# A change to a kernel

A Trainium2 kernel in raw Bass. Each change is traced through the code before it is run; then its result is given, and at the end why.

## The inputs

From the reference program:

~~~python
D_MODEL = 1024
BATCH = 1
SEQ = 512
DEPTH = 4
DEC_BATCH = 1
DEC_SEQ = 256
PAST_LEN = 128
N_MIXERS = 3
N_RWKV = (DEPTH + 2) // 3
N_HYENA = (DEPTH + 1) // 3
N_CONV = DEPTH // 3
WIDTH = D_MODEL
RMS_EPS = 1e-6
LN_EPS = 1e-5
RWKV_HEAD_SIZE = 64
RWKV_HEADS = WIDTH // RWKV_HEAD_SIZE
DECAY_LORA = 64
ICLR_LORA = 64
N_SHIFT_GROUPS = 6
RWKV_COLS = (WIDTH, WIDTH, WIDTH, WIDTH, 2 * DECAY_LORA, 2 * ICLR_LORA)
RWKV_SPLITS = [WIDTH, 2 * WIDTH, 3 * WIDTH, 4 * WIDTH, 4 * WIDTH + 2 * DECAY_LORA]
GN_EPS = 64e-5
HYENA_ORDER = 2
HYENA_SHORT = 3
POS_EMB = 33
POS_BANDS = (POS_EMB - 1) // 2
FILTER_HIDDEN = 64
FILTER_MID_LAYERS = 2
FAST_DECAY_PCT = 0.3
SLOW_DECAY_PCT = 1.5
DECAY_TARGET = 1e-2
CONV_WIDTH = 31
kernel_name = 'hybrid_rwkv7_hyena_conformer_encoder'
~~~

The reference program's inputs, by name, type and shape:

~~~text
x_prompt: float32 [1, 512, 1024]
x_sample: float32 [1, 256, 1024]
c_prompt: float32 [1, 1024]
c_sample: float32 [1, 1024]
norm_g: float32 [4, 1024]
mod_w: float32 [4, 1024, 3072]
mod_b: float32 [4, 3072]
rw_w_in: float32 [2, 1024, 4352]
rw_mu: float32 [2, 6, 1024]
rw_w0: float32 [2, 2, 1024]
rw_w2: float32 [2, 2, 64, 1024]
rw_a0: float32 [2, 2, 1024]
rw_a2: float32 [2, 2, 64, 1024]
rw_k_k: float32 [2, 1024]
rw_k_a: float32 [2, 1024]
rw_r_k: float32 [2, 16, 64]
rw_gn_w: float32 [2, 1024]
rw_gn_b: float32 [2, 1024]
rw_w_out: float32 [2, 1024, 1024]
hy_w_in: float32 [1, 1024, 4096]
hy_short_w: float32 [1, 3, 3072]
hy_short_b: float32 [1, 3072]
hy_f_w1: float32 [1, 33, 64]
hy_f_b1: float32 [1, 64]
hy_f_w_mid: float32 [1, 2, 64, 64]
hy_f_b_mid: float32 [1, 2, 64]
hy_f_freq: float32 [1, 3, 64]
hy_f_w_out: float32 [1, 64, 4096]
hy_f_decay: float32 [1, 4, 1024]
hy_bias: float32 [1, 2, 1024]
hy_w_out: float32 [1, 1024, 1024]
cf_w_in: float32 [1, 1024, 3072]
cf_dw_w: float32 [1, 31, 1024]
cf_dw_b: float32 [1, 1024]
cf_ln_g: float32 [1, 1024]
cf_ln_b: float32 [1, 1024]
cf_w_out: float32 [1, 1024, 1024]
final_g: float32 [1024]
~~~

## The kernel

This version passes the check below. Parts that the changes do not touch are left out, as marked.

~~~python
from contextlib import ExitStack
import numpy as np
import concourse.bass as bass
from concourse import mybir
F32 = mybir.dt.float32
BF16 = mybir.dt.bfloat16
I32 = mybir.dt.int32
ALU = mybir.AluOpType
ACT = mybir.ActivationFunctionType
D = 1024
P = 128
KT = D // P
LP, LS = 512, 256
T = LP + LS
HALF = T // 2
DEPTH = 4
STREAMS = ((0, LP), (LP, LS))
RMS_EPS, LN_EPS, GN_EPS = 1e-6, 1e-5, 64e-5
HEAD = 64
CH = 64
GC = 4
GT = CH * GC
NBF, NREF = 2, 3
E_HALF = float(np.exp(-0.5))
GROUPS = ((0, 0, True, 0), (1, 1, True, 1), (2, 0, True, 2), (2, 1, True, 2), (1, 0, False, 0), (0, 1, False, 1))
GROUP_ORDER = ("packA", "rhs0", "sa0", "ab", "packR", "p0", "score", "modA", "rhs1", "L", "sa1", "z1", "p1", "x0", "mask0", "lora", "u0", "rhs2",
               "decay0", "x1", "mask1", "sa2", "u1", "mask2", "decay1", "p2", "x2", "decay2", "bt", "u2", "modB", "rhs3", "decay3", "V", "x3",
               "rate0", "sa3", "exp", "u3", "rate1", "x4", "p3", "u4")
HEAD_ORDER = ("q", "rhs0", "bonus", "k0", "sa0", "k1", "lora", "p0", "k2", "decay0", "rhs1", "k3",
# ... lines 30 to 32 left out
EARLY = ("lora", "decay0", "decay1", "decay2", "decay3", "exp", "rate0", "rate1")
MOD_TILES = {"modA": ((0, 0), (0, 1), (0, 2), (1, 0), (1, 1), (1, 2)), "modB": ((2, 0), (2, 1), (2, 2))}
MOD_PAIR = 3
POS_EMB = 33
CONV = 31
NV_CF = CONV + 3
NV_HY = 14
NV_RW = 9
RW_VEC = {n: i for i, n in enumerate(("w0f", "w0b", "a0f", "a0b", "k_k", "k_a", "r_k", "gn_w", "gn_b"))}
class Chain:
    def __init__(self, eng, sem, per):
        self.eng, self.sem, self.per = eng, sem, per
        self.base, self.n, self.var, self.ps = 0, 0, None, 0
    def value(self, n):
        return self.base + n if self.var is None else self.var + (self.base + n)
    def mark(self, ins):
        self.n += 1
        ins.then_inc(self.sem, 1)
        return self.n
    def wait(self, n):
        self.eng.wait_ge(self.sem, self.value(n))
    def link(self, ins):
        self.wait(self.mark(ins))
    def loop(self, name, count):
        return _ChainLoop(self, name, count)
class _ChainLoop:
    def __init__(self, chain, name, count):
        self.c, self.name, self.count = chain, name, count
    def __enter__(self):
        c = self.c
        c.base += c.n
        c.n = 0
        self.fori = c.eng.Fori(0, self.count)
        i = self.fori.__enter__()
        self.per = c.per[self.name]
        c.var = i * self.per
        return i
    def __exit__(self, *a):
        c = self.c
        c.var = None
        self.fori.__exit__(*a)
        assert a[0] is not None or c.n == self.per, (self.name, c.n, self.per)
        c.base += c.n * self.count
        c.n = 0
PER = {"act": {"gate": 0}, "dve": {"mod": 0, "gate": 0, "pair": 263, "hy": 82, "cf": 64, "out": 0}}
def trunk_program(nc, a, out, layers=(0, 1, 2, 3)):
    ctx = ExitStack()
    def sb(name, shape, dt=F32):
        return ctx.enter_context(nc.sbuf_tensor(name, shape, dt))
    def sem(name):
        return ctx.enter_context(nc.semaphore(name))
    with ctx:
        BX = sb("BX", [P, KT, T])
        BH = sb("BH", [P, KT, T])
        BD = sb("BD", [P, KT, T])
        BY = sb("BY", [P, KT, T])
        NSLOT = 4
        W = sb("W", [P, NSLOT, KT, P])
        MOD = sb("MOD", [P, DEPTH * 24, 2])
        CT = sb("CT", [P, KT, 2])
        CE = sb("CE", [P, KT, 2])
        NG = sb("NG", [P, (DEPTH + 1) * KT])
        MB = sb("MB", [P, DEPTH * 24])
        GS = sb("GS", [P, KT, 2])
        SQ = sb("SQ", [P, 2, T])
        TT = SQ
        YA = sb("YA", [P, T])
        RS = YA
        XO = SQ
        K1 = sb("K1", [P, 4, P])
        ID, MEAN, HSUM = K1[:, 0, :], K1[:, 1, :], K1[:, 2, :]
        IDB = sb("IDB", [P, P], BF16)
        MSC = sb("MSC", [P, 2, 2, CH])
        MRB = sb("MRB", [P, 2, 2, CH])
        MAB = sb("MAB", [P, 2, 2, CH])
        MST = sb("MST", [P, 2, GT])
        VRW = sb("VRW", [P, 2, KT, NV_RW])
        MU = sb("MU", [P, 2, 6, KT])
        EPSV = sb("EPSV", [P, 3])
        alone = ExitStack()
        def own(name, shape, dt=F32):
            return alone.enter_context(nc.sbuf_tensor(name, shape, dt))
        W2Z = own("W2Z", [P, 2, 2, P])
        TW = own("TW", [P, 2, T])
        VEC = own("VEC", [P, NV_RW + 5])
        KB, RB, VB, KK = (own(n, [P, T]) for n in ("KB", "RB", "VB", "KK"))
        KDS = own("KDS", [P, T])
        LT = own("LT", [P, 2, GT])
        LW, CS, CMM, CML, AA, KD = (own(n, [P, GT]) for n in ("LW", "CS", "CMM", "CML", "AA", "KD"))
        EX = own("EX", [P, 3, GT])
        GIN, GSC = own("GIN", [P, 8]), own("GSC", [P, 3, 8])
        AR = own("AR", [P, 2, GC, 2, 2, CH])
        BK = own("BK", [P, 2, GC, 3, CH])
        RBS = own("RBS", [P, 2, GC, 2, CH])
        PV = own("PV", [P, 2, GC, 2, CH])
        SV = own("SV", [P, 2, GC, 2, CH])
        BT = own("BT", [P, 2, GC, 2, CH])
        DN = EX[:, 0:2, :].rearrange("p a (b x) -> p (a b) x", b=2)
        LN = own("LN", [P, GC, P])
        LNB, L1B, RBF, ZB = (own(n, [P, GC, P], BF16) for n in ("LNB", "L1B", "RBF", "ZB"))
        Z = own("Z", [P, 2, GC, P])
        VG = own("VG", [P, 2])
        RHS, PS = own("RHS", [P, CH]), own("PS", [P, CH])
        CAR = own("CAR", [P, 3, CH])
        alone.close()
        PADW = (CONV - 1) // 2
        CU = own("CU", [P, T + 4 * PADW])
        CV = own("CV", [P, NV_CF])
        CVA = own("CVA", [P, KT, NV_CF])
        CACC = own("CACC", [P, 2, T])
# ... lines 143 to 147 left out
        DNQ = own("DNQ", [P, P])
        HZ = own("HZ", [P, 2, T])
        HWF = own("HWF", [P, 3, HEAD])
        HB = own("HB", [P, 6])
        HTW = own("HTW", [P, 6])
        HKW = own("HKW", [P, 6])
        HFW, HDE = own("HFW", [P, 4, P]), own("HDE", [P, 4, P])
        HVA, HV = own("HVA", [P, KT, NV_HY]), own("HV", [P, NV_HY])
        HU = own("HU", [P, T + 4])
        HX = own("HX", [P, 3, T])
        HT = own("HT", [P, 6, P])
        HSA = own("HSA", [P, 6, P])
        HQA, HQB = own("HQA", [P, 6, P]), own("HQB", [P, 6, P])
        HTM = own("HTM", [P, 6, P])
        HNR = own("HNR", [P, 2, 2, P])
        HKX = own("HKX", [P, 2, 2, P])
        alone.close()
        HF = BX[:, :, :].rearrange("p k t -> p (k t)")[:, 0:6 * 512].rearrange("p (n x) -> p n x", n=6)
        HA = BX[:, :, :].rearrange("p k t -> p (k t)")[:, 3072:6144].rearrange("p (n x) -> p n x", n=6)
        bd = BD[:, :, :].rearrange("p k t -> p (k t)")
        HFS, HFD = (bd[:, o:o + 1536].rearrange("p (n o c) -> p n o c", n=6, o=2) for o in (0, 1536))
        HKR, HKS = (bd[:, o:o + 1536].rearrange("p (n o c) -> p n o c", n=6, o=2) for o in (3072, 4608))
        banks = [ctx.enter_context(nc.psum_tensor(f"bank{i}", [P, 512], F32)) for i in range(8)]
        PJ = banks[0:2]
        SC = banks[2:4]
        IV, IU, SQB, YB = banks[4:8]
# ... lines 174 to 176 left out
        pj_full = [sem(f"pj_full{h}") for h in range(2)]
        pj_free = [sem(f"pj_free{h}") for h in range(2)]
        sc_ready, ce_ready = sem("sc_ready"), sem("ce_ready")
        mod_full, mod_free = sem("mod_full"), sem("mod_free")
        sq_ready, sq_used = sem("sq_ready"), sem("sq_used")
        h_ready, hn_done = sem("h_ready"), sem("hn_done")
        y_ready = sem("y_ready")
        xo_in = [sem(f"xo_in{b}") for b in range(2)]
        x_out = sem("x_out")
# ... lines 186 to 207 left out
        plan = {}
        def phase(key, rounds, slots, products):
            nonlocal prod
            plan[key] = (tuple(ring), prod)
            for s in slots:
                ring[s] += rounds
            prod += products
        NMOD = 1 if layers[0] % 3 == 0 else DEPTH
# ... lines 216 to 218 left out
        for l in layers:
# ... lines 220 to 226 left out
            if l % 3 == 1:
                phase((l, "hy"), 8, range(4), 8 * 4)
            if l % 3 == 2:
                phase((l, "cf"), 8, range(3), 8 * 3)
                phase((l, "ln"), 0, (), 2)
            phase((l, "out"), 2, range(4), 8)
        phase(("final", "norm"), 0, (), 1)
        NRM = {l: n for n, l in enumerate(list(layers) + ["final"])}
        RW = {l: n for n, l in enumerate([l for l in layers if l % 3 == 0])}
        NI = NBF + NREF
        def tok(h):
            return slice(h * HALF, h * HALF + HALF)
        def pj(h):
            return PJ[h][:, 0:HALF]
        H2 = ((slice(0, 64), 0), (slice(64, 128), 1))
        def with_mods(l):
            return NMOD == 1 and l == layers[0]
        def pair_steps(first, last):
            for step in HEAD_ORDER:
                ahead = step in EARLY or (step[0] in "krv" and step[:3] not in ("rhs", "var"))
                if ahead and not last:
                    yield step, True
                elif not ahead and not first:
                    yield step, False
        NB = (IV, IU)
        N2, Z2 = 2 * NI, 2 * NREF
        def half2(ap):
            return ap[:, 0:2 * P].rearrange("p (c x) -> p c x", c=2)
        def order(d):
            return range(GC) if d == 0 else range(GC - 1, -1, -1)
        def bc(ap, n, at=1):
            return ap.unsqueeze(at).to_broadcast([ap.shape[0]] + list(ap.shape[1:at]) + [n] + list(ap.shape[at:]))
        cfv_ready, cf_tanh, cu_zero, cf_conv, ln_sq = (sem(n) for n in ("cfv_ready", "cf_tanh", "cu_zero", "cf_conv", "ln_sq"))
        ln_c, ln_t, ln_r = sem("ln_c"), sem("ln_t"), sem("ln_r")
# ... lines 261 to 263 left out
        HPE = ("filter", "norm", "spectrum", "v_time", "u0", "y0", "z_time", "u1", "y1")
        HDV = ("decay", "v", "windowed", "sides", "x1", "kernel", "x2", "q0", "z0", "q1", "y")
        HAC = ("window", "v_time", "z_time")
        def at(eng, sem_, names, j, name):
            eng.wait_ge(sem_, j * len(names) + (names.index(name) + 1))
        HY_CONST = ((DC5, "dc5"), (DS5, "ds5"), (DC2, "dc2"), (DS2, "ds2"), (DP5, "dp5"), (DP2, "dp2"), (DI5, "di5"), (DI2, "di2"),
                    (DNQ, "dnq"), (HZ[:, 0, :], "hz"), (HWF, "hwf"), (HB, "hb"), (HTW, "htw"), (HKW, "hkw"), (HVA, "hyv"))
        block = ctx.enter_context(nc.Block())
        NTL = ((0, 4, LP), (4, 2, LS))
# ... lines 273 to 275 left out
            def one(j, first):
                for s, grp in enumerate((2, 0, 1, 3)):
                    load(s, cols(a["hy_w_in"][0], j + grp * KT), free[s] if first else (pj_full[1], j * 4 + (base + s - 3)))
                if not first:
                    at(sp, hy_pe, HPE, j - 1, "filter")
                else:
                    sp.wait_ge(mlp_arg, 1)
                sp.dma_start(HFW[0:HEAD, :, :], a["hy_f_w_out"][0].rearrange("r (x c) -> r x c", x=4)[:, :, bass.ds(j * P, P)]).then_inc(hyp_ready, 16)
                if not first:
                    at(sp, hy_act, HAC, j - 1, "window")
                sp.dma_start(HDE[:, :, :], dec[:, bass.ds(j * P, P)].partition_broadcast(P)).then_inc(hyd_ready, 16)
# ... lines 287 to 292 left out
        def _(sp):
# ... lines 294 to 299 left out
            def cols(w, j):
                return w[:, bass.ds(j * P, P)].rearrange("(k p) c -> p k c", p=P)
            free = [None] * NSLOT
            def load(s, src, after):
                if after is not None:
                    sp.wait_ge(*after)
                sp.dma_start(W[:, s, :, :], src).then_inc(w_ready[s], 16)
            def tiles(key, rounds, source):
                base = plan[key][1]
                slots = 2 if key[1] == "lora" else 4
                user = (lambda i, s: (w_used[s], i + base)) if key[1] == "mod" else (lambda i, s: (pj_full[1], i * 4 + (base + s - 3)))
                for s in range(slots):
                    load(s, source(0, s), free[s])
                if rounds > 1:
                    with sp.Fori(1, rounds) as i:
                        for s in range(slots):
                            load(s, source(i, s), user(i, s))
                for s in range(slots):
                    free[s] = user(rounds, s)
            for l in range(NMOD):
                tiles((l, "mod"), 6, lambda i, s: cols(a["mod_w"][l], i * 4 + s))
            for l in layers:
                if l % 3 == 0:
# ... lines 323 to 327 left out
                    def mods(sp, j, first):
                        n = MOD_PAIR * (DEPTH - 1)
                        tiles_ = [MOD_TILES[step][g] for g in range(6) for step in ("modA", "modB") if g < len(MOD_TILES[step])]
                        for i, (m, t) in enumerate(tiles_):
                            load(3, cols(a["mod_w"][m + 1], j * MOD_PAIR + t), free[3] if first and i == 0 else (mod_used, j * n + i))
                    def pair(j, first):
                        for s, grp in enumerate((1, 0, 2)):
                            load(s, cols(win, j + grp * KT), free[s] if first else (pj_full[1], j * 3 + (base + s - 2)))
                        if not first:
                            sp.wait_ge(lo_full, j * 6 + rw * KT * 6)
                        else:
                            sp.wait_ge(w2_zero, 2 * rw + 2)
                        for d in range(2):
                            for m, name in enumerate(("rw_w2", "rw_a2")):
                                sp.dma_start(W2Z[d * 64:(d + 1) * 64, d, m, :],
                                             a[name][inst, d][:, bass.ds(j * P, P)]).then_inc(w2_ready, 16)
                    pair(0, True)
                    if with_mods(l):
# ... lines 346 to 355 left out
                if l % 3 == 2:
                    wout = a["cf_w_out"][0]
                    base = plan[(l, "cf")][1]
                    def cf(j, first):
                        for s, grp in enumerate((1, 0, 2)):
                            load(s, cols(a["cf_w_in"][0], j + grp * KT), free[s] if first else (pj_full[1], j * 3 + (base + s - 2)))
                    sp.wait_ge(h_ready, KT * (NRM[l] + 1))
                    sp.dma_start(CVA[:, :, :], a["cfv"]).then_inc(cfv_ready, 16)
                    cf(0, True)
                    with sp.Fori(1, KT) as j:
                        cf(j, False)
                    for s in range(3):
                        free[s] = (pj_full[1], (KT - 1) * 3 + base + s + 1)
                if l % 3 == 1:
                    wout = a["hy_w_out"][0]
                    sp.wait_ge(h_ready, KT * (NRM[l] + 1))
                    for dst, src in HY_CONST:
                        sp.dma_start(dst[:], a[src]).then_inc(hyc_ready, 16)
# ... lines 374 to 500 left out
        def pe_between(pe, J, first, last, pb, wb, mods):
            N = J if first else J + 1
# ... lines 503 to 532 left out
        def pe_pair(pe, J, last, pb, wb, mods):
            for g in range(6):
                for step in GROUP_ORDER:
                    if step[:-1] in ("rhs", "sa", "p"):
                        if g:
                            pe_chunk(pe, J, g - 1, step, mods)
                    elif step[:3] == "mod":
                        if mods:
                            pe_mod(pe, J, g, step, wb)
                    elif step in EARLY:
                        if g < 5:
                            pe_group(pe, J, g + 1, step, pb)
                    else:
                        pe_group(pe, J, g, step, pb)
            pe_between(pe, J, False, last, pb, wb, mods)
        def pe_hyena(pe, l, product, weights, done):
# ... lines 549 to 559 left out
            def at_(sem_, names, j, name):
                at(pe, sem_, names, j, name)
            def project(j, s, halves=(0, 1)):
                weights((l, "hy"), s, j)
                for h in halves:
                    pe.wait_ge(pj_free[h], j * 4 + (base + s + 1))
                    for k in range(KT):
                        mm = pe.matmul(pj(h), W[:, s, k, :], BH[:, k, tok(h)], start=(k == 0), stop=(k == KT - 1))
                    mm.then_inc(pj_full[h], 1)
            def time_major(src, j, step):
                for n in range(6):
                    b, o = (banks[6], n) if n < 4 else (banks[7], n - 4)
                    mm = pe.transpose(b[:, o * P:(o + 1) * P], src[:, n * P:(n + 1) * P], ID)
                mm.then_inc(hy_pe, 1)
            def forward(j):
                for n0, nt, ln in NTL:
                    DC, DS, DP = (DC5, DS5, DP5) if nt == 4 else (DC2, DS2, DP2)
                    for side in range(2):
                        for kt in range(nt):
                            o = (banks[2 + side][:, kt * P:(kt + 1) * P] if nt == 4 else
                                 banks[4][:, (side * 2 + kt) * P:(side * 2 + kt + 1) * P])
                            for t in range(nt):
                                lhs = DC[:, t, kt * P:(kt + 1) * P] if side == 0 else (DP[:, t, :] if kt == 0 else DS[:, t, kt * P:(kt + 1) * P])
                                mm = pe.matmul(o, lhs, HT[:, n0 + t, :], start=(t == 0), stop=(t == nt - 1))
                mm.then_inc(hy_pe, 1)
            def inverse(j):
                for n0, nt, ln in NTL:
                    DC, DS, DI = (DC5, DS5, DI5) if nt == 4 else (DC2, DS2, DI2)
                    o = banks[5 if nt == 4 else 6][:, 0:ln]
                    for kt in range(nt):
                        pe.matmul(o, HQA[:, n0 + kt, :], DC[:, kt, :], start=(kt == 0), stop=False)
                        mm = pe.matmul(o, HQB[:, n0 + kt, :], DI[:, :] if kt == 0 else DS[:, kt, :], start=False, stop=(kt == nt - 1))
                mm.then_inc(hy_pe, 1)
            def tile(j, last):
# ... lines 594 to 607 left out
                for n0, nt, ln in NTL:
                    DC, DS = (DC5, DS5) if nt == 4 else (DC2, DS2)
# ... lines 610 to 642 left out
        def _(pe):
            pe.sem_inc(sq_used, 2)
            pe.sem_inc(seq_done, 2)
            def product(n, lhs, rhs, nk, wait_k=None):
                for h in range(2):
                    pe.wait_ge(pj_free[h], n + 1)
                    for k in range(nk):
                        mm = pe.matmul(pj(h), lhs(k), rhs(k, h), start=(k == 0), stop=(k == nk - 1))
                    if h == 0:
                        mm.then_inc(pj_full[h], 1)
                return mm
# ... lines 654 to 661 left out
            def norm(l):
                n, prods = NRM[l], plan[(l, "norm")][1]
                if n == 0:
                    pe.wait_ge(const_ready, 160)
                for k in range(KT):
                    pe.wait_ge(sq_ready, n * KT + k + 1)
                    for h in range(2):
                        if k == 0:
                            pe.wait_ge(pj_free[h], prods + 1)
                        mm = pe.matmul(pj(h), MEAN, SQ[:, k % 2, tok(h)], start=(k == 0), stop=(k == KT - 1))
                    mm.then_inc(sq_used, 1)
                pe.wait_ge(sq_used, n * KT + KT + 2)
                pe.sem_inc(pj_full[0], 1)
                pe.sem_inc(pj_full[1], 1)
            def weights(key, s, i):
                pe.wait_ge(w_ready[s], i * 16 + (plan[key][0][s] * 16 + 16))
            def done(mm, s):
                mm.then_inc(pj_full[1], 1)
            for l in layers:
# ... lines 681 to 703 left out
                    pe_pair(pe, J0 + KT - 1, True, pb, wb, mods)
                if l % 3 == 2:
                    pe.wait_ge(h_ready, KT * (NRM[l] + 1))
                    base = plan[(l, "cf")][1]
                    with pe.Fori(0, KT) as j:
                        for s in range(3):
                            weights((l, "cf"), s, j)
                            done(product(j * 3 + (base + s), lambda k: W[:, s, k, :], lambda k, h: BH[:, k, tok(h)], KT), s)
                    base = plan[(l, "ln")][1]
                    pe.wait_ge(cf_conv, KT)
                    product(base, lambda k: MEAN, lambda k, h: BD[:, k, tok(h)], KT).then_inc(pj_full[1], 1)
                    for h in range(2):
                        pe.wait_ge(pj_free[h], base + 2)
# ... lines 717 to 815 left out
        def act_between(act, J, first, last, pb):
            N = J if first else J + 1
# ... lines 818 to 846 left out
        def act_pair(act, J, last, pb):
            for g in range(6):
                for step in GROUP_ORDER:
                    if step[:-1] in ("rhs", "sa", "p"):
                        if g:
                            act_chunk(act, J, g - 1, step)
                    elif step in EARLY:
                        if g < 5:
                            act_group(act, J, g + 1, step)
                    else:
                        act_group(act, J, g, step)
            act_between(act, J, False, last, pb)
        def act_hyena(act, l):
# ... lines 860 to 863 left out
            def padded(j, s):
                for h in range(2):
                    act.wait_ge(pj_full[h], j * 4 + (base + s + 1))
                    segs = ((0, HALF, 1),) if h == 0 else ((HALF, LP, 1), (LP, T, 3))
                    for t0, t1, o in segs:
                        ins = act.copy(HU[:, o + t0:o + t1], PJ[h][:, t0 - h * HALF:t1 - h * HALF])
                    ins.then_inc(pj_free[h], 1)
            def time_copy(j, step):
                at(act, hy_pe, HPE, j, step)
                act.copy(HT[:, 0:4, :], banks[6][:, :].rearrange("p (n c) -> p n c", n=4))
                act.copy(HT[:, 4:6, :], banks[7][:, 0:2 * P].rearrange("p (n c) -> p n c", n=2)).then_inc(hy_act, 1)
            with act.Fori(0, KT) as j:
# ... lines 876 to 885 left out
                for h in range(2):
                    act.wait_ge(pj_full[h], j * 4 + (base + 4))
                    act.activation(TT[:, 0, tok(h)], pj(h), ACT.Tanh, scale=0.5).then_inc(hy_g, 1)
                time_copy(j, "z_time")
        @block.scalar
        def _(act):
            C = Chain(act, act_c, PER["act"])
            for h in range(2):
                act.sem_inc(pj_free[h], 1)
            act.sem_inc(var_rt, 1)
            act.sem_inc(bt_read, 1)
            act.wait_ge(c_ready, 16)
            C.link(act.activation(CE[:, :, :], CT[:, :, :], ACT.Tanh, scale=0.5))
            act.sem_inc(ce_ready, 1)
            def norm(l):
                n, pn = NRM[l], plan[(l, "norm")][1]
                for k in range(KT):
                    if n == 0:
                        act.wait_ge(x_ready, 16 * KT)
                        if k == 0:
                            act.wait_ge(const_ready, 160)
                    elif k == 0:
                        for h in range(2):
                            act.wait_ge(pj_free[h], pn + 1)
                    act.wait_ge(sq_used, n * KT + k + 1)
                    act.activation(SQ[:, k % 2, :], BX[:, k, :], ACT.Square).then_inc(sq_ready, 1)
                if n:
                    act.wait_ge(hn_done, n)
                for h in range(2):
                    act.wait_ge(pj_full[h], pn + 1)
                    ins = act.activation(RS[:, tok(h)], pj(h), ACT.Sqrt, bias=EPSV[:, 0:1])
                    ins.then_inc(pj_free[h], 1)
            for l in layers:
                norm(l)
                if l % 3 == 0:
                    rw = RW[l]
                    base = plan[(l, "gate")][1]
                    with C.loop("gate", 2) as i:
                        for s in range(4):
                            for h in range(2):
                                act.wait_ge(pj_full[h], i * 4 + (base + s + 1))
                                act.wait_ge(pj_free[h], i * 4 + (base + s))
                                act.activation(TT[:, s % 2, tok(h)], pj(h), ACT.Tanh, scale=0.5).then_inc(g_tanh[h], 1)
                    base = plan[(l, "lora")][1]
                    for s in range(2):
                        for h in range(2):
                            act.wait_ge(pj_full[h], base + s + 1)
                            ins = act.activation(TW[:, s, tok(h)], pj(h), ACT.Tanh if s == 0 else ACT.Copy)
                            ins.then_inc(pj_free[h], 1)
# ... lines 935 to 943 left out
                if l % 3 == 2:
                    base = plan[(l, "cf")][1]
                    with act.Fori(0, KT) as j:
                        for n2, s in ((0, 0), (1, 2)):
                            for h in range(2):
                                act.wait_ge(pj_full[h], j * 3 + (base + s + 1))
                                act.wait_ge(pj_free[h], j * 3 + (base + s - 1) + (0 if s else 1))
                                ins = act.activation(TT[:, n2, tok(h)], pj(h), ACT.Tanh, scale=0.5)
                                ins.then_inc(pj_free[h] if s == 0 else cf_tanh, 1)
                    base = plan[(l, "ln")][1]
                    act.wait_ge(ln_c, 1)
                    for k in range(KT):
                        if k >= 2:
                            act.wait_ge(ln_r, k - 1)
                        act.activation(SQ[:, k % 2, :], BD[:, k, :], ACT.Square).then_inc(ln_sq, 1)
                    for h in range(2):
                        act.wait_ge(pj_full[h], base + 2)
                        act.activation(RS[:, tok(h)], pj(h), ACT.Sqrt, bias=EPSV[:, 2:3]).then_inc(pj_free[h], 1)
                    for k in range(KT):
                        act.wait_ge(ln_t, k + 1)
                        act.activation(TT[:, k % 2, :], BD[:, k, :], ACT.Tanh, scale=0.5).then_inc(cf_tanh, 1)
                if l % 3 == 1:
                    act_hyena(act, l)
# ... lines 967 to 969 left out
            for k in range(KT):
                act.wait_ge(h_ready, n * KT + k + 1)
                act.dma_start(out[k * P:(k + 1) * P, :], BH[:, k, :]).then_inc(x_out, 16)
            act.wait_ge(x_out, 16 * KT * (n + 1))
        def out_dve(v, C, l):
# ... lines 975 to 991 left out
        def dve_between(v, C, l, J, j, first, last, pb):
            inst, mods = l // 3, with_mods(l)
            N, n = (J, j) if first else (J + 1, j + 1)
            V = lambda n: VEC[:, RW_VEC[n]:RW_VEC[n] + 1]
# ... lines 996 to 1045 left out
        def dve_vectors(v, C, inst, n):
            src = VRW[:, inst, n, :] if type(n) is int else VRW[:, inst, bass.ds(n, 1), :].squeeze(1)
            C.link(v.tensor_copy(VEC[:, 0:NV_RW], src))
            C.mark(v.tensor_scalar(VEC[:, NV_RW:NV_RW + 4], VEC[:, 0:4], 0.5, None, ALU.mult))
            C.link(v.tensor_scalar(VEC[:, NV_RW + 4:NV_RW + 5], VEC[:, RW_VEC["k_a"]:RW_VEC["k_a"] + 1], -1.0, 1.0, ALU.mult, ALU.add))
            v.sem_inc(vec_ready, 1)
# ... lines 1052 to 1104 left out
        def dve_group(v, C, J, g, step, seen):
# ... lines 1106 to 1109 left out
            V = lambda n: VEC[:, RW_VEC[n]:RW_VEC[n] + 1]
# ... lines 1111 to 1194 left out
                        v.wait_ge(z_ready, q * Z2 + 2 * (r - NBF - 1) + f + 1)
                    v.tensor_tensor(z, z, half2(NB[f]), ALU.add).then_inc(z_ready, 1)
        def dve_conformer(v, C, l):
            base = plan[(l, "cf")][1]
            v.wait_ge(cfv_ready, 16)
            C.link(v.memset(CU[:, :], 0.0))
            starts = (PADW, LP + 3 * PADW)
            with C.loop("cf", KT) as j:
                C.link(v.tensor_copy(CV[:, :], CVA[:, bass.ds(j, 1), :].squeeze(1)))
                for h in range(2):
                    v.wait_ge(pj_free[h], j * 3 + (base + 2))
                    v.wait_ge(pj_full[h], j * 3 + (base + 2))
                    segs = ((0, HALF, 0),) if h == 0 else ((HALF, LP, 0), (LP, T, 1))
                    for t0, t1, st in segs:
                        o = starts[st] + t0 - STREAMS[st][0]
                        ins = v.scalar_tensor_tensor(CU[:, o:o + t1 - t0], TT[:, 0, t0:t1], 1.0, PJ[h][:, t0 - h * HALF:t1 - h * HALF],
                                                     ALU.add, ALU.mult)
                    ins.then_inc(pj_free[h], 1)
                for h in range(2):
                    v.wait_ge(cf_tanh, j * 2 + h + 1)
                    ins = v.scalar_tensor_tensor(BY[:, bass.ds(j, 1), tok(h)].squeeze(1), TT[:, 1, tok(h)], 1.0, pj(h), ALU.add, ALU.mult)
                    ins.then_inc(pj_free[h], 1)
                for h in range(2):
                    v.wait_ge(pj_free[h], j * 3 + (base + 4))
                last = {}
                for tap in range(CONV):
                    for st, (t0, ln) in enumerate(STREAMS):
                        src = CU[:, starts[st] - PADW + tap:starts[st] - PADW + tap + ln]
                        dst = CACC[:, 0, t0:t0 + ln]
                        w = CV[:, tap:tap + 1]
                        if tap == 0:
                            ins = v.tensor_scalar(dst, src, w, None, ALU.mult)
                        else:
                            C.wait(last[st])
                            ins = v.scalar_tensor_tensor(dst, src, w, dst, ALU.mult, ALU.add)
                        last[st] = C.mark(ins)
                C.wait(last[1])
                C.link(v.tensor_scalar(BD[:, bass.ds(j, 1), :].squeeze(1), CACC[:, 0, :], 0.5, CV[:, CONV:CONV + 1], ALU.mult, ALU.add))
                v.sem_inc(cf_conv, 1)
            base = plan[(l, "ln")][1]
            for h in range(2):
                v.wait_ge(pj_full[h], base + 1)
                v.tensor_tensor(BD[:, :, tok(h)], BD[:, :, tok(h)], bc(pj(h), KT), ALU.subtract).then_inc(pj_free[h], 1)
            for h in range(2):
                v.wait_ge(pj_free[h], base + 2)
            v.sem_inc(ln_c, 1)
            for h in range(2):
                v.wait_ge(pj_free[h], base + 3)
            C.link(v.reciprocal(RS[:, :], RS[:, :]))
            t = [C.mark(v.tensor_tensor(BD[:, k, :], BD[:, k, :], RS[:, :], ALU.mult)) for k in range(KT)]
            for k in range(KT):
                C.wait(t[k])
                C.link(v.tensor_scalar(BD[:, k, :], BD[:, k, :], CVA[:, k, CONV + 1:CONV + 2], CVA[:, k, CONV + 2:CONV + 3], ALU.mult, ALU.add))
                v.sem_inc(ln_t, 1)
                v.wait_ge(cf_tanh, KT * 2 + k + 1)
                C.link(v.scalar_tensor_tensor(TT[:, k % 2, :], TT[:, k % 2, :], 1.0, BD[:, k, :], ALU.add, ALU.mult))
                C.link(v.scalar_tensor_tensor(BY[:, k, :], TT[:, k % 2, :], 0.25, BY[:, k, :], ALU.mult, ALU.mult))
                v.sem_inc(y_ready, 1)
        def dve_hyena(v, C, l):
# ... lines 1254 to 1262 left out
            for i in range(3):
                v.wait_ge(mlp_full, i + 1)
                z = HZ[0:HEAD, (i + 1) % 2, :]
                for b, (n0, nt, ln) in enumerate(NTL):
                    t = C.mark(v.tensor_scalar(z[:, n0 * P:n0 * P + ln], SC[b][0:HEAD, 0:ln], HB[0:HEAD, i:i + 1], HB[0:HEAD, 3 + i:4 + i], ALU.add, ALU.mult))
                C.wait(t)
                r = RS[0:HEAD, :]
                C.link(v.tensor_scalar(r, z, float(1 / (2 * np.pi)), magic, ALU.mult, ALU.add))
# ... lines 1271 to 1306 left out
            def gated(j, o, step, x):
                at(v, hy_pe, HPE, j, step)
                for b, (t0, ln) in enumerate(STREAMS):
                    t = C.mark(v.scalar_tensor_tensor(HX[:, 2, t0:t0 + ln], HX[:, 2, t0:t0 + ln], HV[:, 12 + o:13 + o], banks[5 + b][:, 0:ln],
                                                      ALU.mult, ALU.add))
                C.wait(t)
                C.link(v.tensor_tensor(HX[:, 2, :], HX[:, 2, :], x, ALU.mult))
            with C.loop("hy", KT) as j:
# ... lines 1315 to 1356 left out
                for h in range(2):
                    v.wait_ge(hy_g, j * 2 + h + 1)
                    v.scalar_tensor_tensor(BY[:, bass.ds(j, 1), tok(h)].squeeze(1), TT[:, 0, tok(h)], 1.0, pj(h), ALU.add, ALU.mult).then_inc(pj_free[h], 1)
                for h in range(2):
                    v.wait_ge(pj_free[h], j * 4 + (base + 5))
# ... lines 1362 to 1368 left out
        def _(v):
            C = Chain(v, dve_c, PER["dve"])
            v.sem_inc(mod_free, 1)
            v.sem_inc(ir_ready, 1)
            v.sem_inc(y_read, 1)
            v.wait_ge(c_ready, 16)
            v.wait_ge(ce_ready, 1)
            C.link(v.scalar_tensor_tensor(CE[:, :, :], CE[:, :, :], 1.0, CT[:, :, :], ALU.add, ALU.mult))
            v.tensor_scalar(CT[:, :, :], CE[:, :, :], 0.5, None, ALU.mult).then_inc(sc_ready, 1)
            v.wait_ge(const_ready, 160)
            C.link(v.tensor_copy(IDB[:, :], ID))
# ... lines 1380 to 1386 left out
            def norm(l):
                n = NRM[l]
                ll = l if l != "final" else DEPTH
                if l != "final":
                    ng = NG[:, l * KT:(l + 1) * KT]
                    C.link(v.tensor_scalar(GS[:, :, :], MOD[:, l * 24 + KT:l * 24 + 2 * KT, :], 1.0, None, ALU.add))
                    C.link(v.tensor_tensor(GS[:, :, :], GS[:, :, :], ng.unsqueeze(2).to_broadcast([P, KT, 2]), ALU.mult))
                for h in range(2):
                    v.wait_ge(pj_free[h], plan[(l, "norm")][1] + 2)
                C.link(v.reciprocal(RS[:, :], RS[:, :]))
                for k in range(KT):
                    t = C.mark(v.tensor_tensor(BD[:, k, :], BX[:, k, :], RS[:, :], ALU.mult))
                    if k == KT - 1:
                        C.wait(t)
                for k in range(KT):
                    if l == "final":
                        ins = v.tensor_scalar(BH[:, k, :], BD[:, k, :], NG[:, DEPTH * KT + k:DEPTH * KT + k + 1], None, ALU.mult)
                    else:
                        for s, (t0, ln) in enumerate(STREAMS):
                            ins = v.tensor_scalar(BH[:, k, t0:t0 + ln], BD[:, k, t0:t0 + ln], GS[:, k, s:s + 1],
                                                  MOD[:, l * 24 + k, s:s + 1], ALU.mult, ALU.add)
                    t = C.mark(ins)
                C.wait(t)
                v.sem_inc(h_ready, KT)
                v.sem_inc(hn_done, 1)
            def lerp(dst, l, i):
                inst = l // 3
                for k in range(KT):
                    t = C.mark(v.scalar_tensor_tensor(dst[:, k, :], BD[:, k, :], MU[:, inst, i, k:k + 1], BH[:, k, :], ALU.mult, ALU.add))
                C.wait(t)
            for l in layers:
                norm(l)
                if l % 3 == 0:
                    rw, inst = RW[l], l // 3
                    for t0, ln in STREAMS:
                        C.mark(v.tensor_tensor(BD[:, :, t0 + 1:t0 + ln - 1], BH[:, :, t0:t0 + ln - 2], BH[:, :, t0 + 2:t0 + ln], ALU.add))
                        C.mark(v.tensor_copy(BD[:, :, t0:t0 + 1], BH[:, :, t0 + 1:t0 + 2]))
                        t = C.mark(v.tensor_copy(BD[:, :, t0 + ln - 1:t0 + ln], BH[:, :, t0 + ln - 2:t0 + ln - 1]))
                    C.wait(t)
                    C.link(v.scalar_tensor_tensor(BD[:, :, :], BD[:, :, :], 0.5, BH[:, :, :], ALU.mult, ALU.subtract))
                    lerp(BX, l, 3)
# ... lines 1428 to 1438 left out
                    for s, i in ((0, 4), (1, 5)):
                        for h in range(2):
                            v.wait_ge(pj_full[h], plan[(l, "lora")][1] + s)
                        lerp(BX, l, i)
                        v.sem_inc(lerp_ready, 1)
                    for h in range(2):
                        v.wait_ge(pj_full[h], plan[(l, "lora")][1] + 2)
                    lerp(BX, l, 0)
                    for k in range(KT):
                        C.link(v.scalar_tensor_tensor(YA[:, :], BD[:, k, :], MU[:, inst, 1, k:k + 1], BH[:, k, :], ALU.mult, ALU.add))
                        C.link(v.scalar_tensor_tensor(BD[:, k, :], BD[:, k, :], MU[:, inst, 2, k:k + 1], BH[:, k, :], ALU.mult, ALU.add))
                        C.link(v.tensor_copy(BH[:, k, :], YA[:, :]))
                    v.sem_inc(lerp_ready, 3)
                    J0 = rw * KT
                    pb = plan[(l, "pair")][1] - J0 * 3
# ... lines 1454 to 1466 left out
        def _(pool):
            for l, rw in RW.items():
                pool.wait_ge(h_ready, KT * (NRM[l] + 1))
                for d in range(2):
                    pool.memset(W2Z[(1 - d) * 64:(2 - d) * 64, d, :, :], 0.0).then_inc(w2_zero, 1)
                with pool.Fori(rw * KT, rw * KT + KT) as J:
                    for g in range(6):
                        p, q = g % 2, J * 6 + g
                        pool.wait_ge(seq_done, q + 1)
                        pool.sem_inc(zero_turn, 1)
                        pool.memset(AR[64:128, p, :, :, 0, :], 0.0)
                        pool.memset(AR[0:64, p, :, :, 1, :], 0.0).then_inc(zero_ready, 1)
_STREAM_ARRAYS = ("hy_w_in", "hy_w_out", "hy_f_w_out", "hy_f_decay", "cf_w_in", "cf_w_out", "mod_w", "rw_w_in", "rw_w_out", "rw_w2", "rw_a2")
def constants():
# ... lines 1481 to 1495 left out
    eps = np.tile(np.array([RMS_EPS, GN_EPS, LN_EPS], np.float32), (P, 1))
# ... lines 1497 to 1499 left out
    for name, n0, ln in (("5", 0, LP), ("2", 4, LS)):
# ... lines 1501 to 1525 left out
def _chan(x):
    x = np.asarray(x)
    x = x.reshape(x.shape[:-1] + (-1, P))
    return np.ascontiguousarray(np.moveaxis(x, -1, 0))
# ... lines 1530 to 1556 left out
def kernel(**inputs):
    import concourse.bacc as bacc
    from concourse.bass_utils import run_bass_kernel_spmd
    maps = layout(inputs)
    nc = bacc.Bacc("TRN2", target_bir_lowering=False, num_devices=1)
    a = {k: nc.dram_tensor("in_" + k, v.shape, F32, kind="ExternalInput").ap() for k, v in maps.items()}
    a["xs"] = nc.dram_tensor("x_scratch", (DEPTH, D, T), F32, kind="Internal").ap()
    out = nc.dram_tensor("y", (D, T), F32, kind="ExternalOutput").ap()
    trunk_program(nc, a, out)
    r = run_bass_kernel_spmd(nc, [{"in_" + k: v for k, v in maps.items()}], core_ids=[0])
    y = np.asarray(r.results[0]["y"])
    return (np.ascontiguousarray(y[:, :LP].T)[None], np.ascontiguousarray(y[:, LP:].T)[None])
~~~

## The check

Each version is built for the chip and then run in the instruction-level simulator with its race detector on. The run must end, and the outputs must be finite and agree with the reference within bounds. A version can fail by a data race, a semaphore race, a deadlock, NaN or inf, wrong values, a read of memory that it has not written, or a refusal by the build. The simulator fills memory that was never written with NaN and refuses most reads of bytes that still belong to an earlier tile. The race detector takes semaphore waits and drains, with what follows from them, as order. Queue order serves between TensorE's matmuls and transposes, except in the row-tile case below; on another engine it does not order a compute instruction's write after an earlier compute instruction's read, whatever the distance. It also counts as data races, when nothing orders them, two engines on one PSUM bank and 32-partition quadrant, reads included; two matmuls from different row tiles of one tiling mode into one bank and quadrant; and two Pool instructions in which different Q7 cores both read or both write the same 16 partitions, the cores being counted from each operand's start partition. A wait on an engine's compute instruction covers its earlier compute instructions. Most reads of SBUF or PSUM bytes last written under another tensor's name are refused, padding included.

## Change 1, to the kernel above

~~~diff
--- before.py
+++ after.py
@@ -108,6 +108,7 @@
         MST = sb("MST", [P, 2, GT])
         VRW = sb("VRW", [P, 2, KT, NV_RW])
         MU = sb("MU", [P, 2, 6, KT])
+        MUD = sb("MUD", [P, KT])
         EPSV = sb("EPSV", [P, 3])
         alone = ExitStack()
         def own(name, shape, dt=F32):
@@ -179,7 +180,7 @@
         sc_ready, ce_ready = sem("sc_ready"), sem("ce_ready")
         mod_full, mod_free = sem("mod_full"), sem("mod_free")
         sq_ready, sq_used = sem("sq_ready"), sem("sq_used")
-        h_ready, hn_done = sem("h_ready"), sem("hn_done")
+        xn_ready, h_ready, hn_done = sem("xn_ready"), sem("h_ready"), sem("hn_done")
         y_ready = sem("y_ready")
         xo_in = [sem(f"xo_in{b}") for b in range(2)]
         x_out = sem("x_out")
@@ -248,6 +249,7 @@
                     yield step, True
                 elif not ahead and not first:
                     yield step, False
+        CB = (banks[0:2], banks[2:4], banks[4:6])
         NB = (IV, IU)
         N2, Z2 = 2 * NI, 2 * NREF
         def half2(ap):
@@ -708,7 +710,11 @@
                     with pe.Fori(0, KT) as j:
                         for s in range(3):
                             weights((l, "cf"), s, j)
-                            done(product(j * 3 + (base + s), lambda k: W[:, s, k, :], lambda k, h: BH[:, k, tok(h)], KT), s)
+                            for h in range(2):
+                                pe.wait_ge(pj_free[h], j * 3 + (base + s - 1))
+                                for k in range(KT):
+                                    mm = pe.matmul(CB[s][h][:, 0:HALF], W[:, s, k, :], BH[:, k, tok(h)], start=(k == 0), stop=(k == KT - 1))
+                                mm.then_inc(pj_full[h], 1)
                     base = plan[(l, "ln")][1]
                     pe.wait_ge(cf_conv, KT)
                     product(base, lambda k: MEAN, lambda k, h: BD[:, k, tok(h)], KT).then_inc(pj_full[1], 1)
@@ -915,6 +921,13 @@
                     act.wait_ge(pj_full[h], pn + 1)
                     ins = act.activation(RS[:, tok(h)], pj(h), ACT.Sqrt, bias=EPSV[:, 0:1])
                     ins.then_inc(pj_free[h], 1)
+                if l != "final":
+                    for k in range(KT):
+                        act.wait_ge(xn_ready, n * KT + k + 1)
+                        for st, (t0, ln) in enumerate(STREAMS):
+                            ins = act.activation(BH[:, k, t0:t0 + ln], BD[:, k, t0:t0 + ln], ACT.Identity, scale=GS[:, k, st:st + 1],
+                                                 bias=MOD[:, l * 24 + k, st:st + 1])
+                        ins.then_inc(h_ready, 1)
             for l in layers:
                 norm(l)
                 if l % 3 == 0:
@@ -948,7 +961,7 @@
                             for h in range(2):
                                 act.wait_ge(pj_full[h], j * 3 + (base + s + 1))
                                 act.wait_ge(pj_free[h], j * 3 + (base + s - 1) + (0 if s else 1))
-                                ins = act.activation(TT[:, n2, tok(h)], pj(h), ACT.Tanh, scale=0.5)
+                                ins = act.activation(TT[:, n2, tok(h)], CB[s][h][:, 0:HALF], ACT.Tanh, scale=0.5)
                                 ins.then_inc(pj_free[h] if s == 0 else cf_tanh, 1)
                     base = plan[(l, "ln")][1]
                     act.wait_ge(ln_c, 1)
@@ -1207,12 +1220,12 @@
                     segs = ((0, HALF, 0),) if h == 0 else ((HALF, LP, 0), (LP, T, 1))
                     for t0, t1, st in segs:
                         o = starts[st] + t0 - STREAMS[st][0]
-                        ins = v.scalar_tensor_tensor(CU[:, o:o + t1 - t0], TT[:, 0, t0:t1], 1.0, PJ[h][:, t0 - h * HALF:t1 - h * HALF],
+                        ins = v.scalar_tensor_tensor(CU[:, o:o + t1 - t0], TT[:, 0, t0:t1], 1.0, CB[1][h][:, t0 - h * HALF:t1 - h * HALF],
                                                      ALU.add, ALU.mult)
                     ins.then_inc(pj_free[h], 1)
                 for h in range(2):
                     v.wait_ge(cf_tanh, j * 2 + h + 1)
-                    ins = v.scalar_tensor_tensor(BY[:, bass.ds(j, 1), tok(h)].squeeze(1), TT[:, 1, tok(h)], 1.0, pj(h), ALU.add, ALU.mult)
+                    ins = v.scalar_tensor_tensor(BY[:, bass.ds(j, 1), tok(h)].squeeze(1), TT[:, 1, tok(h)], 1.0, CB[2][h][:, 0:HALF], ALU.add, ALU.mult)
                     ins.then_inc(pj_free[h], 1)
                 for h in range(2):
                     v.wait_ge(pj_free[h], j * 3 + (base + 4))
@@ -1243,9 +1256,11 @@
             C.link(v.reciprocal(RS[:, :], RS[:, :]))
             t = [C.mark(v.tensor_tensor(BD[:, k, :], BD[:, k, :], RS[:, :], ALU.mult)) for k in range(KT)]
             for k in range(KT):
-                C.wait(t[k])
-                C.link(v.tensor_scalar(BD[:, k, :], BD[:, k, :], CVA[:, k, CONV + 1:CONV + 2], CVA[:, k, CONV + 2:CONV + 3], ALU.mult, ALU.add))
-                v.sem_inc(ln_t, 1)
+                for n in ((0, 1) if k == 0 else (k + 1,) if k + 1 < KT else ()):
+                    C.wait(t[n])
+                    v.tensor_scalar(BD[:, n, :], BD[:, n, :], CVA[:, n, CONV + 1:CONV + 2], CVA[:, n, CONV + 2:CONV + 3],
+                                    ALU.mult, ALU.add).then_inc(ln_t, 1)
+                v.wait_ge(ln_t, k + 1)
                 v.wait_ge(cf_tanh, KT * 2 + k + 1)
                 C.link(v.scalar_tensor_tensor(TT[:, k % 2, :], TT[:, k % 2, :], 1.0, BD[:, k, :], ALU.add, ALU.mult))
                 C.link(v.scalar_tensor_tensor(BY[:, k, :], TT[:, k % 2, :], 0.25, BY[:, k, :], ALU.mult, ALU.mult))
@@ -1394,21 +1409,16 @@
                 for h in range(2):
                     v.wait_ge(pj_free[h], plan[(l, "norm")][1] + 2)
                 C.link(v.reciprocal(RS[:, :], RS[:, :]))
-                for k in range(KT):
-                    t = C.mark(v.tensor_tensor(BD[:, k, :], BX[:, k, :], RS[:, :], ALU.mult))
-                    if k == KT - 1:
-                        C.wait(t)
-                for k in range(KT):
-                    if l == "final":
-                        ins = v.tensor_scalar(BH[:, k, :], BD[:, k, :], NG[:, DEPTH * KT + k:DEPTH * KT + k + 1], None, ALU.mult)
-                    else:
-                        for s, (t0, ln) in enumerate(STREAMS):
-                            ins = v.tensor_scalar(BH[:, k, t0:t0 + ln], BD[:, k, t0:t0 + ln], GS[:, k, s:s + 1],
-                                                  MOD[:, l * 24 + k, s:s + 1], ALU.mult, ALU.add)
-                    t = C.mark(ins)
-                C.wait(t)
-                v.sem_inc(h_ready, KT)
-                v.sem_inc(hn_done, 1)
+                if l == "final":
+                    t = [C.mark(v.tensor_tensor(BD[:, k, :], BX[:, k, :], RS[:, :], ALU.mult)) for k in range(KT)]
+                    for k in range(KT):
+                        C.wait(t[k])
+                        v.tensor_scalar(BH[:, k, :], BD[:, k, :], NG[:, DEPTH * KT + k:DEPTH * KT + k + 1], None, ALU.mult).then_inc(h_ready, 1)
+                else:
+                    for k in range(KT):
+                        v.tensor_tensor(BD[:, k, :], BX[:, k, :], RS[:, :], ALU.mult).then_inc(xn_ready, 1)
+                    v.wait_ge(h_ready, KT * (n + 1))
+                    v.sem_inc(hn_done, 1)
             def lerp(dst, l, i):
                 inst = l // 3
                 for k in range(KT):
@@ -1444,10 +1454,13 @@
                     for h in range(2):
                         v.wait_ge(pj_full[h], plan[(l, "lora")][1] + 2)
                     lerp(BX, l, 0)
+                    C.link(v.tensor_tensor(MUD[:, :], MU[:, inst, 2, :], MU[:, inst, 1, :], ALU.subtract))
+                    t = [C.mark(v.scalar_tensor_tensor(BH[:, k, :], BD[:, k, :], MU[:, inst, 1, k:k + 1], BH[:, k, :], ALU.mult, ALU.add))
+                         for k in range(KT)]
                     for k in range(KT):
-                        C.link(v.scalar_tensor_tensor(YA[:, :], BD[:, k, :], MU[:, inst, 1, k:k + 1], BH[:, k, :], ALU.mult, ALU.add))
-                        C.link(v.scalar_tensor_tensor(BD[:, k, :], BD[:, k, :], MU[:, inst, 2, k:k + 1], BH[:, k, :], ALU.mult, ALU.add))
-                        C.link(v.tensor_copy(BH[:, k, :], YA[:, :]))
+                        C.wait(t[k])
+                        n_ = C.mark(v.scalar_tensor_tensor(BD[:, k, :], BD[:, k, :], MUD[:, k:k + 1], BH[:, k, :], ALU.mult, ALU.add))
+                    C.wait(n_)
                     v.sem_inc(lerp_ready, 3)
                     J0 = rw * KT
                     pb = plan[(l, "pair")][1] - J0 * 3
~~~

### Trace

**Step 1. The hunks in order.**
- `MUD` [P, KT] F32: 32 bytes per partition.
- New semaphore `xn_ready`.
- `CB`: three bank pairs, banks 0–1, 2–3 and 4–5.
- PE conformer: product `s` goes to `CB[s][h]`; the wait on `pj_free[h]` becomes `j*3 + (base+s-1)`.
- ACT `norm`: the affine into `BH` moves here, waiting on `xn_ready` and raising `h_ready` per k.
- ACT conformer: the Tanh reads `CB[s][h]`.
- DVE conformer: the gate multiplies read `CB[1]` and `CB[2]`.
- DVE conformer tail: the affine runs one k ahead, raising `ln_t` on the instruction.
- DVE `norm`: writes `BD`, raises `xn_ready`, then waits on `h_ready`.
- RWKV lerp: `BH` in place, then `BD` through `MUD`.

**Step 2. The lerp hunk.** `BH = BD*mu1 + BH` comes first, then `BD = BD*(mu2-mu1) + BH`, which equals the old `BH + mu2*BD`. `MUD` is written under `C.link` before its readers. `C.wait(t[k])` orders the new `BH[k]` write and the earlier read of `BD[k]` before the second operation. `C.wait(n_)` covers them all before `lerp_ready`, and also before the next RWKV layer rewrites `MUD`. The values and the order hold.

**Step 3. ACT norm.** Does ACT read `GS` after DVE wrote it? Both `GS` operations are linked before the `BD` multiplies that raise `xn_ready`. For layer index n, ACT waits for `n*KT + k + 1`, so 1..8 for n=0 and 9..16 for n=1. Each k has two stream activations, and the increment sits on the second, which covers the first. Scale and bias are [P,1] SBUF operands, which the Trainium skill (ScalarE: Activation LUTs) allows. DVE waits `h_ready >= KT*(n+1)`, so its later rewrites of `BD`, `BX` and `BH` follow ACT's reads and its own multiplies. In "final", n=4, DVE raises `h_ready` itself from 32, with ACT's earlier 32 already waited for. ACT's next write of `RS` waits `hn_done >= n`, raised after all four layer norms. This closes.

**Step 4. Conformer tail.** At k=0, n=0 and 1 are issued; at k=1, n=2. ACT's Tanh for k=2 overwrites `TT[:,0]` once `ln_t` is 3. That increment comes in iteration k=1, after both linked multiplies of k=0 have finished with `TT[:,0]`. At k=7 no affine is issued and `ln_t` 8 was raised at k=6. DVE waits `ln_t >= k+1` before reading its own `BD[k]`. This closes. The loop "cf" still marks 1 + 62 + 1 = 64 per trip.

**Step 5. Bank entry and exit.** The first trip writes banks 2–5, which hyena used. PE waits for `h_ready` of this norm, which comes after the preceding DVE work in program order with its waits; hyena's hidden lines cannot be checked in full. On exit, PE waits `cf_conv >= KT` and `product(base)` waits for the full `pj_free`. No fault is visible there.

**Step 6. The count of `pj_free` in the loop.** There is one initial increment, so freeing product m (with everything before) gives m+2. Write B = base. Product n = 3j+B+s reuses the pair of n-3, whose freeing gives n-1 = `j*3 + (base+s-1)`. The arithmetic is right if the frees come in product order. Three accesses free in a trip: ACT after its Tanh of s=0, DVE after the `CU` multiply (s=1), DVE after the `BY` multiply (s=2).

Are the frees still in order across trips? Formerly PE's s=0 of trip j waited for `3j+B+1`, hence for s=2 of trip j-1 to be freed. Take j=1. PE's s=0 now waits only for `B+2`, the free of s=0 in trip 0. It can therefore write banks 0–1 and raise `pj_full` to B+4 while DVE is still on s=2 of trip 0.

ACT in trip 1 then waits `pj_full >= B+4` and `pj_free >= j*3 + (base-1) + 1 = B+3`. The value B+3 is reached when DVE frees s=1 of trip 0. Nothing makes ACT wait for DVE's `BY` multiply of trip 0. ACT's Tanh of s=0 in trip 1 and DVE's `BY` multiply of trip 0 are thus unordered, and each adds 1 to the same `pj_free[h]`.

**Step 7. Which waits see the difference.** From B+3, the value B+4 can come from either increment.
- DVE, at the end of trip 0: `v.wait_ge(pj_free[h], j*3 + (base + 4))` is B+4, meant for its own s=2 free, and ACT's increment can satisfy it.
- PE, trip 1, s=2: `j*3 + (base+s-1)` is B+4, meant for the last reader of banks 4–5. ACT's free of s=0 can meet it, and the matmul may then write banks 4–5 while DVE reads them.
- ACT, trip 1, s=2: `j*3 + (base+s-1) + 0` is B+4. Its own s=0 increment can meet it, so the Tanh may overwrite `TT[:,1]` still being read by DVE.

Does some other wait restore the order? ACT's s=2 also waits on `pj_full` B+6, but PE's guard for that product is the same ambiguous value. PE's s=1 wait is B+3, which says only that s=1 of trip 0 is free. `weights` counts loads, and SP reloads slots on `pj_full[1]`, which PE raises. `cf_tanh` runs from ACT to DVE only. DVE's s=1 of trip 1 waits `B+5`, which needs both increments, but it stands behind DVE's own s=2 and orders neither PE nor ACT. Nothing closes it.

A middle trip, j=4, gives the same: from 12+B, the next increment may be ACT's s=0 of trip 4 or DVE's s=2 of trip 3, and the waits stand at 13+B. The last trip j=7 stands at 22+B.

**Step 8. Other checks.** No deadlock follows: of DVE, ACT's s=0 of trip j needs only earlier work, and DVE's s=1 needs that ACT free. PE owns banks 0–5 here, with ACT and DVE on different banks at any one time where the guards hold. `scalar_tensor_tensor` takes one PSUM input each, as the skill page on PSUM requires.

**Step 9. Weighing.** The certain fault is the shared counter: two engines raise `pj_free[h]` without order, and waits at `3j+B+1` can be met by either. It holds on every schedule as a missing order. The overwrites of banks 4–5 and `TT[:,1]` are consequences lying behind those waits, and need an unlucky timing to show as wrong data. The ambiguous increment and wait are met before them, so a semaphore race is forecast, with a data race as the nearest alternative.

Verdict before the run: it fails with a semaphore race (chance of passing: 6 in 100).

### Result

The version failed with a semaphore race.

~~~text
SemaphoreRace: Activation (I-8814) increments semaphore 113:pj_free0 from 89 to 90 and is not ordered after DVE (I-13263)'s wait for it >= 89, which can be met by DVE (I-13249) (incremented it to 89) and also by this update: on hardware the wait may pass after either.
~~~

## Trying a fix

Step 6 found this: Activation's 89 to 90 is the next trip's s=0 free; DVE's I-13249 is the previous trip's s=2 free, and I-13263 the wait at step 7's first bullet. PE's relaxed wait exposed ACT's one-too-low `+ 1`; mending ACT keeps PE's lead.

~~~diff
--- before.py
+++ after.py
@@ -961,5 +961,5 @@
                             for h in range(2):
                                 act.wait_ge(pj_full[h], j * 3 + (base + s + 1))
-                                act.wait_ge(pj_free[h], j * 3 + (base + s - 1) + (0 if s else 1))
+                                act.wait_ge(pj_free[h], j * 3 + (base + 1))
                                 ins = act.activation(TT[:, n2, tok(h)], CB[s][h][:, 0:HALF], ACT.Tanh, scale=0.5)
                                 ins.then_inc(pj_free[h] if s == 0 else cf_tanh, 1)
~~~

ACT's first free of a trip now follows all earlier frees: 3j+B+1 counts the previous trip's last one. The frees then form one chain, ACT, DVE, DVE, so waits by PE and DVE become unambiguous. In trip 0 the value B+1 is already present, so no deadlock follows. For s=2 the count is unchanged. The remaining risk is a hidden fault in the norm handover or the entry into banks 2 to 5. Chance of passing: 86 in 100.

The patched version passed the check.

The run confirms that raising ACT's wait closes the race in the simulator; no chip ran it. It cures the fault: every raise of `pj_free[h]` in the loop now follows the one before. PE's guards and the separate bank pairs stay. ACT's first Tanh of a trip can no longer start before DVE's previous `BY` multiply, although its bank pair and `TT[:, 0]` do not need that order.

## Why change 1 failed

Where every increment adds 1, a wait for at least a count is safe only if each increment that it does not count comes after the wait, or after the increments that it counts. In the passing kernel `product` waited for n+1, so PE's first product of a trip followed the previous trip's `BY` free, and ACT's Tanh waited for that product.

The reported wait passing early looks mild, since `CU` is already written. But PE's s=2 guard and ACT's guard on `TT[:, 1]` take the same ambiguous value. A chip could overwrite data DVE is still reading, and the Trainium skill's PSUM page says a matmul racing a VectorE read raises a collision error (not run).

The trace in hindsight. The forecast was right, and steps 6 and 7 decided it. Step 5 rested on left-out hyena lines; the simulator accepts the same bank entry in the patched version. That pass also takes in the unchanged norm, lerp and conformer-tail hunks, for the simulator alone and not one by one. The overwrites of banks 4–5 and `TT[:,1]` named in step 7 are ruled out in the patched version: its guards keep their counts, and ACT's next free can no longer stand in for DVE's.

To carry over. When a single buffer becomes several and the producer's wait is loosened, check each wait on a counter that more than one engine raises, each time by 1: an increment that the wait does not count must come after the wait or after the increments that it counts. Trace the late free of one trip against the early free of the next.
